# A change to a kernel

A Trainium2 kernel in raw Bass. Each change is traced through the code before it is run; then its result is given, and at the end why.

## The inputs

From the reference program:

~~~python
D_MODEL = 1024
BATCH = 1
SEQ = 512
DEPTH = 2
N_EVEN = (DEPTH + 1) // 2
N_ODD = DEPTH // 2
HG_HEADS = 4
HG_DK = 128
HG_DV = 128
HG_WIDTH = HG_HEADS * HG_DK
HG_CHUNK = 32
CV_CH = D_MODEL - HG_HEADS * HG_DV
CV_K = 31
IN_COLS = 4 * HG_WIDTH + 2 * CV_CH
POOL_WINDOWS = (2, 4, 8, 16)
POOL_GROUPS = len(POOL_WINDOWS)
POOL_CH = D_MODEL // POOL_GROUPS
MEM_LEN = 256
XA_HEADS = 4
XA_DH = D_MODEL // XA_HEADS
D_FF = -(-(8 * D_MODEL) // (3 * 256)) * 256
ALPHA = (2 * DEPTH) ** 0.25
BETA = (8 * DEPTH) ** -0.25
LN_EPS = 1e-5
RMS_EPS = 1e-6
N_A_LAYERS = DEPTH // 2
N_B_LAYERS = DEPTH - N_A_LAYERS
GLA_HEADS = 4
GLA_KEY_DIM = D_MODEL // 2
GLA_VAL_DIM = D_MODEL
GLA_HK = GLA_KEY_DIM // GLA_HEADS
GLA_HV = GLA_VAL_DIM // GLA_HEADS
GLA_GATE_RANK = 16
GLA_GATE_NORM = 16.0
GLA_CHUNK = 64
A_PROJ = 2 * GLA_KEY_DIM + 2 * GLA_VAL_DIM + GLA_GATE_RANK
SWA_HEAD_DIM = 64
SWA_Q_HEADS = D_MODEL // SWA_HEAD_DIM
SWA_GROUP = 8
SWA_KV_HEADS = SWA_Q_HEADS // SWA_GROUP
def setup_inputs(seed=0):
    out = dict(first_inputs(seed))
    for name, value in second_inputs(seed + 1).items():
        if name != "x":
            out[name + "_2"] = value
    return out
def setup_inputs(seed=0):
    import zlib
    import numpy as np
    out = dict(_drawn_inputs(seed))
    spreads = {}
    factors = {'lb_param': 4.502,
     'mem_ln_g': 8.0,
     'mem_ln_b': 3.469,
     'hg_norm_g': 8.0,
     'cv_b': 5.804,
     'cv_ln_g': 8.0,
     'cv_ln_b': 8.0,
     'pool_scale': 6.3,
     'a_onorm_2': 4.872,
     'kv_norm_2': 8.0,
     'b_sinks_2': 35.172,
     'ln_mlp_2': 3.784,
     'ln_final_2': 7.449}
    for name, (base, spread) in spreads.items():
        noise = np.random.default_rng([zlib.crc32(name.encode()), seed]).standard_normal(out[name].shape)
        drawn = base * np.exp(spread * noise) if base else spread * noise
        out[name] = __import__('jax').numpy.asarray(drawn.astype(out[name].dtype))
    for name, factor in factors.items():
        out[name] = (out[name] * factor).astype(out[name].dtype)
    return out
~~~

## The kernel

This version passes the check below. Parts that the changes do not touch are left out, as marked.

~~~python
import math
from contextlib import ExitStack
import numpy as np
import concourse.bass as bass
from concourse import mybir
F32 = mybir.dt.float32
F32R = mybir.dt.float32r
U32 = mybir.dt.uint32
ACT = mybir.ActivationFunctionType
ALU = mybir.AluOpType
AX = mybir.AxisListType
D, T, P = 1024, 512, 128
KT = D // P
TT = T // P
MEM = 256
MT = MEM // P
# ... lines 17 to 20 left out
HEADS = 4
# ... lines 22 to 31 left out
UNITS = {}
N_UNITS = 0
for _name, _n in STAGES:
    UNITS[_name] = N_UNITS
# ... lines 36 to 82 left out
FILL = {}
def side(n):
    return (n + (n > UNITS["skv"])) % 2
def plan_banks():
    used, full = [0] * 8, [0] * 8
    def fill(key, bank, unit=None):
        FILL[key] = (bank, used[bank], 0, unit, full[bank] + 1, 0)
        used[bank] += 1
        full[bank] += unit is None
# ... lines 92 to 95 left out
        for key, b, unit in fills:
# ... lines 97 to 102 left out
    def pair(stage, j):
        n = UNITS[stage] + j
        fill((stage, j, 0), 2 * side(n))
        fill((stage, j, 1), 2 * side(n) + 1, n)
# ... lines 107 to 117 left out
    def gla():
        for h in range(HEADS + 1):
# ... lines 120 to 122 left out
            for head in (0, 1) if h == 0 else (h + 1,):
                if head < HEADS:
                    fill(("gla", "scores", head), 4)
                    fill(("gla", "kend", head), 5)
            if h < HEADS:
                fill(("gla", "o", h, 0), 6)
# ... lines 129 to 152 stand in the diff
                step(j - 2)
            pair(stage, j)
        for s in range(2, steps):
# ... lines 156 to 204 left out
            c += k + 1
        for f in downs(name, "last", c):
            fill(*f)
# ... lines 208 to 214 stand in the diff
            pairs("mixo", 4)
        else:
            def pool_values(g):
# ... lines 218 to 269 left out
SUMMED = 2
POOL_TILES = 4 * KT
HG_FILLER = [("mk0", j) for j in range(4)] + [("mv0", j) for j in range(4)]
# ... lines 273 to 281 left out
        self.eng, self.sem, self.n, self.i, self.per = eng, sem, 0, None, 0
    def step(self, ins):
        ins.then_inc(self.sem, 1)
        self.n += 1
        return self.n
    def wait(self, n=None):
        self.eng.wait_ge(self.sem, at(self.i, self.per, self.n if n is None else n))
# ... lines 289 to 297 left out
    def next(self, name, k=1):
        self.n[name] = self.n.get(name, 0) + k
        self.eng.wait_ge(self.sems[name], self.n[name])
    def skip(self, name, k):
        self.n[name] = self.n.get(name, 0) + k
SIGNALS = [
    "first_hi", "first_lo",
    "x_hi",
    "tile_ready",
# ... lines 307 to 330 left out
def build(nc, x, mem, params, consts, table, w_gk2, sinks, w, out):
    scratch = nc.dram_tensor("rel_scratch", [16, P, 384], F32, kind="Internal").ap()
    with ExitStack() as ctx:
        def sb(stack, name, shape, dt=F32):
            return stack.enter_context(nc.sbuf_tensor(name, shape, dt))
        def new_sem(name):
            return ctx.enter_context(nc.semaphore(name))
        sem = {n: new_sem(n) for n in SIGNALS}
# ... lines 339 to 352 left out
        ident = sb(ctx, "ident", [P, P])
        ones = sb(ctx, "ones", [P, P])
# ... lines 355 to 362 left out
        rsum = sb(ctx, "rsum", [P, 2, TT])
        rsnk = sb(ctx, "rsnk", [P, 2, TT])
        rinv = sb(ctx, "rinv", [P, 2, TT])
        hdec = sb(ctx, "hdec", [P, 2, 16])
        hmask = gmask = sb(ctx, "mask", [P, P])
        nskb = sb(ctx, "nskb", [P, 16])
        eps = sb(ctx, "eps", [P, 1])
# ... lines 370 to 376 left out
        kend_hg = sb(alias, "kend_hg", [P, KT, T])[:, KT // 2:, :]
# ... lines 378 to 381 left out
        sum_x = sb(ctx, "sum_x", [P, T])
        sum_q = sb(ctx, "sum_q", [P, T])
        sq = sb(ctx, "sq", [P, 2, T])
        vh1 = sb(alias, "vh1", [P, D], F32R)
        alias.close()
        mean = sb(ctx, "mean", [P, T])
        rstd = sb(ctx, "rstd", [P, T])
# ... lines 389 to 391 left out
        mk = sb(first, "mk", [P, KT, MEM])
        vl0 = sb(alias, "vl0", [P, MT * D], F32R)
        alias.close()
        mv = sb(first, "mv", [P, MT * D])
        mixer = ExitStack()
        hb = sb(mixer, "hb", [P, HEADS, T])
        hk = sb(mixer, "hk", [P, HEADS, T])
        hq = sb(mixer, "hq", [P, HEADS, T])
# ... lines 400 to 406 stand in the diff
        mixer.close()
        mk1 = sb(first, "mk1", [P, KT, MEM])
        vl1 = sb(alias, "vl1", [P, MT * D], F32R)
# ... lines 410 to 468 left out
        bias = sb(swa_mem, "bias", [P, 16, 2 * P])
# ... lines 470 to 478 left out
        def bank(key):
            return banks[FILL[key][0]]
        def wait_full(eng, key, i=None):
            b, _, _, unit, n, per = FILL[key]
            if unit is None:
                eng.wait_ge(bank_full[b], at(i, per, n))
            else:
                eng.wait_ge(unit_used, at(i, per, unit + 1))
        def wait_free(eng, key, i=None):
            b, n, per = FILL[key][:3]
            if n:
                eng.wait_ge(bank_free[b], at(i, per, n))
        def wait_drained(eng, key, i=None):
            b, n, per = FILL[key][:3]
            eng.wait_ge(bank_free[b], at(i, per, n + 1))
        def free(ins, key):
            ins.then_inc(bank_free[FILL[key][0]], 1)
        def col(name, k=0):
            c = COL[name] + k
            return prm[:, c:c + 1]
        LN_TAIL = {"mixn0": "mix", "mixn1": "mix", "xan0": "xa", "xan1": "xa", "ffnn0": "ffn", "ffnn1": "ffn"}
        def pair_keys(stage, n=4):
# ... lines 501 to 573 left out
        def _(pe):
            seen = Seen(pe, sem)
            def mm(dst, a, b, start, stop):
                return pe.matmul(dst, a, b, start=start, stop=stop)
# ... lines 578 to 581 left out
            def full(ins, key):
                b, _, _, unit, _, _ = FILL[key]
                ins.then_inc(bank_full[b] if unit is None else unit_used, 1)
# ... lines 585 to 589 left out
                seen.next("tile_ready")
# ... lines 591 to 693 left out
            def mem_src(k):
                return memh[:, k, :], meml[:, k, :]
            def filler(stage):
                for j in range(2):
                    if stage[:2] == "mk":
# ... lines 699 to 787 stand in the diff
                    wait_free(pe, ("gla", "scores", h))
                    for t in range(TT):
                        a = slice(t * P, (t + 1) * P)
                        last = mm(bank(("gla", "scores", h))[:, a], gk[:, h, a], gq[:, h, a], True, True)
                    full(last, ("gla", "scores", h))
                    wait_free(pe, ("gla", "kend", h))
# ... lines 794 to 797 left out
                def within_chunks(h, half):
                    key = ("gla", "o", h, half)
                    wait_free(pe, key)
                    for s in range(2):
                        t = 2 * half + s
                        mm(bank(key)[:, s * 2 * P:(s + 1) * 2 * P], sum_x[:, t * P:(t + 1) * P],
                           gv[:, t, h * 2 * P:(h + 1) * 2 * P], s == 0, False)
                def state_steps(h, t):
                    for c in range(2):
                        if 2 * t + c == 2 * TT - 1:
                            continue
                        key = ("gla", "ds", h, 2 * t + c)
                        wait_free(pe, key)
                        r = slice(64 * c, 64 * c + 64)
                        full(mm(bank(key)[:, 0:2 * P], kT[r, t * P:(t + 1) * P],
                                gv[r, t, h * 2 * P:(h + 1) * 2 * P], True, True), key)
                def across_chunks(h, t):
                    key = ("gla", "o", h, t // 2)
                    for c in range(2):
# ... lines 817 to 819 left out
                        wait_drained(pe, ("gla", "ds", h, i - 1))
# ... lines 821 to 824 left out
                def feature_major(h):
                    for half in range(2):
                        wait_drained(pe, ("gla", "o", h, half))
                    for d in range(2):
                        key = ("gla", "oT", h, d)
                        wait_free(pe, key)
                        for t in range(TT):
                            last = pe.transpose(bank(key)[:, t * P:(t + 1) * P], osc[:, t, d * P:(d + 1) * P], ident[:, :])
                        full(last, key)
# ... lines 834 to 981 left out
            feature_unit("q", 1)
            token_half("v", 0, 0, xtile, TT)
            token_half("v", 0, 1, xtile, TT)
# ... lines 985 to 991 stand in the diff
                    pe.wait_ge(w_lo_ready, c + 1)
                    for m in range(2):
                        wait_free(pe, ("mixo", j, m))
                for k in tiles:
                    if ready:
                        ready(k)
                    for m in range(2):
                        last = mm3(bank(("mixo", j, m))[:, :], weights(c, k * 256 + m * P, P), xtile(k), k == 0, k == KT - 1)
# ... lines 1000 to 1005 stand in the diff
            mixed(0, range(4, KT), tile_ready)
            mixed(1, range(4, KT))
            feature_unit("mixo", 2)
# ... lines 1009 to 1145 left out
                    half_unit("sq", 1 + it // 4, it // 2 % 2, range(4 * (it % 2), 4 * (it % 2) + 4), ytile)
# ... lines 1147 to 1194 left out
            feature_unit("sq", 0, ytile, ready=tile_and_sums("r2"))
# ... lines 1196 to 1212 left out
        def _(act):
            seen = Seen(act, sem)
            steps = Tally(act, act_steps)
            def give(ins, name):
                ins.then_inc(sem[name], 1)
# ... lines 1218 to 1230 left out
            def drain(key, dst, src, func=ACT.Copy, i=None, **kw):
                wait_full(act, key, i)
                free(act.activation(dst, src, func, **kw), key)
            def drain_pair(stage, j, dst, n=T, func=ACT.Copy, **kw):
                for m in range(2):
                    drain((stage, j, m), dst(m), bank((stage, j, m))[:, 0:n], func, **kw)
# ... lines 1237 to 1240 left out
            def high(k, src, scale=None, dst=None):
                kw = {} if scale is None else {"scale": scale}
                give(act.activation((xh if dst is None else dst)[:, k, :], src, ACT.Copy, **kw), "x_hi")
# ... lines 1244 to 1247 left out
            def root_mean_square(key, n):
                wait_full(act, key)
                free(act.activation(rstd[:, :], bank(key)[:, :], ACT.Ln, scale=1.0 / n, bias=eps[:, :]), key)
                wait_drained(act, key)
                give(act.activation(rstd[:, :], rstd[:, :], ACT.Exp, scale=-0.5), "rstd_ready")
# ... lines 1253 to 1320 left out
            def chunks(name, final_squares=True):
# ... lines 1322 to 1326 left out
                def up(tag, c, chunk, i=None):
                    if not (gate and tag == "first"):
                        split_hi(c + 1, i, per)
                    if gate:
                        for m in range(2):
                            key = (name, tag, "g", m)
                            drain(key, sil[:, m, :], bank(key)[:, :], ACT.Silu, i)
                        split_hi(c + 2, i, per)
                    for m in range(2):
# ... lines 1336 to 1338 left out
                        else:
                            act.wait_ge(sem["hf_ready"], at(i, 4, 2 * (base - 2 * FFN_CHUNKS + chunk) + m + 1))
# ... lines 1341 to 1362 left out
                for k in range(KT):
                    wait_drained(act, (name, "last", "d", k))
                    if name == "mlp0":
                        high(k, xs[:, k, :], col("kvn", k))
                    else:
# ... lines 1368 to 1437 stand in the diff
                    if h == 0:
                        seen.next("b_ready", HEADS)
                    if h:
                        seen.next("kq_ready")
                        wait_full(act, ("gla", "kend", h - 1))
                    give(act.activation(geb[:, :], gb[:, h, :], ACT.Exp, scale=1.0 / 16.0), "eb_ready")
                    give(act.activation(genb[:, :], gb[:, h, :], ACT.Exp, scale=-1.0 / 16.0), "eb_ready")
                def scaled_rows(h, half):
# ... lines 1446 to 1448 left out
                    for s in range(2):
                        t = 2 * half + s
                        last = act.activation(osq[:, s, :], bank(key)[:, s * 2 * P:(s + 1) * 2 * P], ACT.Square,
                                              accum_out=rsum[:, h % 2, t:t + 1])
                    steps.step(last)
                    steps.wait()
                    steps.step(act.activation(r, rsum[:, h % 2, 2 * half:2 * half + 2], ACT.Ln, scale=1.0 / (2 * P), bias=eps[:, :]))
                    steps.wait()
                    steps.step(act.activation(r, r, ACT.Exp, scale=-0.5))
                    steps.wait()
# ... lines 1459 to 1463 left out
                def outputs(h):
                    for d in range(2):
                        wait_drained(act, ("gla", "oT", h, d))
                        high(2 * h + d, mh[:, h % 2, d, :])
                prepare(0)
                last_values()
                for h in range(HEADS):
                    drain(("gla", "kend", h), kT[:, :], bank(("gla", "kend", h))[:, :])
# ... lines 1472 to 1487 left out
            def cross_attention(l):
                name = f"xa{l}"
                def step(h):
# ... lines 1491 to 1499 left out
                    if h < HEADS:
                        seen.next("rowmax_ready")
                        for t in range(TT):
                            key = (name, "s", h, t // 2)
                            last = act.activation(pr[:, h % 2, t, :], bank(key)[:, (t % 2) * MEM:(t % 2 + 1) * MEM], ACT.Exp,
                                                  bias=rmax[:, h % 2, t:t + 1], accum_out=rsum[:, h % 2, t:t + 1])
# ... lines 1506 to 1523 left out
            act.activation(w_hi[:, 0, UNIT // 2:], w_raw[:, 0, UNIT // 2:], ACT.Copy).then_inc(w_hi_ready, 1)
            for k in range(4, KT):
                if k % 2 == 0:
                    act.wait_ge(x_loaded[k // 2 + 1], 16)
# ... lines 1528 to 1534 stand in the diff
            split_hi(U + 2)
            split_hi(U + 3)
            drain_pair("ag1", 0, lambda m: cacc[:, 2 + m, :], func=ACT.Sigmoid)
# ... lines 1538 to 1556 left out
            drain_pair("q", 0, lambda m: hq[:, m, :])
# ... lines 1558 to 1562 left out
            steps.wait()
            give(act.activation(memh[:, :, :].rearrange("p k t -> p (k t)"), mk[:, :, :].rearrange("p k t -> p (k t)"), ACT.Copy), "memn_ready")
            drain_pair("q", 1, lambda m: hq[:, 2 + m, :])
# ... lines 1566 to 1568 left out
            def values_out():
                for t in range(TT):
                    drain(("v", 0, t), hv[:, t, :], bank(("v", 0, t))[:, :])
            split_hi(UNITS["v"] + 1)
            split_hi(UNITS["v"] + 2)
            def conv_squares():
# ... lines 1575 to 1582 stand in the diff
                steps.step(act.activation(cacc[:, k, :], cacc[:, k, :], ACT.Silu, scale=col("cv_g", k), bias=col("cv_lb", k)))
                steps.wait()
                high(4 + k, cacc[:, k, :])
            act.preload_act_table_set("natural_log_exp_and_others")
            residual(pair_keys("mixo"), UNITS["mixo"], 4, None, first=1)
            for l in range(2):
# ... lines 1589 to 1591 left out
                queries_ahead(lambda j: j and split_hi(UNITS[f"xq{l}"] + j + 1),
                              lambda j: drain_pair(f"xq{l}", j, lambda m: qf[:, 2 * j + m, :], scale=0.0625),
# ... lines 1594 to 1600 left out
                if l == 0:
                    n = UNITS[FILLER["ffnn0"]] + 2
                    seen.skip("tile_ready", POOL_TILES)
                    def values_out(g):
                        for half in range(2):
                            key = ("pool", "z", g, half)
                            drain(key, zt[:, g, 2 * half:2 * half + 2, :],
                                  bank(key)[:, :].rearrange("p (t n) -> p t n", t=2))
                    def scaled(k):
                        seen.next("tile_ready")
# ... lines 1611 to 1725 left out
        def _(dve):
# ... lines 1727 to 1729 left out
            def give(ins, name):
                ins.then_inc(sem[name], 1)
                made[name] = made.get(name, 0) + 1
# ... lines 1733 to 1749 left out
            def rest(k, src, gain=None, hi=None, lo=None):
                h, l = (xh if hi is None else hi)[:, k, :].bitcast(F32), (xl if lo is None else lo)[:, k, :]
                seen.next("x_hi")
                if gain is None:
                    return dve.tensor_tensor(l, src, h, ALU.subtract)
                return dve.scalar_tensor_tensor(l, src, gain, h, ALU.mult, ALU.subtract)
# ... lines 1756 to 1766 left out
            def add_to_sums(k, has_mean, x_at, tiles=KT, late=SUMMED):
                if k == 0 or k >= tiles - late:
                    return
                if has_mean:
                    add_to_sum_x(k, x_at)
                add_to_sum_q(k, tiles, late)
# ... lines 1773 to 1796 left out
                            give(rest(k, xs[:, k, :], col(gain, k), yh, yl), "tile_ready")
                        sums_behind(k, keys, has_mean, 0 if gain else 1)
                    for k in () if not gain or j == n_units - 1 else (2 * j, 2 * j + 1):
                        give(rest(k, xs[:, k, :], col(gain, k), yh, yl), "tile_ready")
# ... lines 1801 to 1860 left out
                give(rest(k, xs[:, k, :]), "tile_ready")
# ... lines 1862 to 1932 left out
            def conv_taps(pair):
                done = [0, 0]
                for j in range(TAPS):
                    for m in range(2):
# ... lines 1937 to 1939 left out
                        if j == 0:
                            ins = dve.tensor_scalar(a, u, wj, col("cv_b", ct), ALU.mult, ALU.add)
                        else:
                            dve.wait_ge(dve_steps, done[m])
                            ins = dve.scalar_tensor_tensor(a, u, wj, a, ALU.mult, ALU.add)
# ... lines 1945 to 1949 left out
            conv = {"it": iter(())}
            def taps(n):
# ... lines 1952 to 2051 stand in the diff
                def prepare(h):
                    dec = hdec[:, h % 2, 0:8]
                    seen.next("eb_ready", 2)
# ... lines 2055 to 2057 left out
                    steps.wait()
# ... lines 2059 to 2061 left out
                def state_steps(h, t):
                    for c in range(2):
# ... lines 2064 to 2067 left out
                        src = bank(key)[:, 0:2 * P]
                        to = gs[:, ((i + 1) % 8) * 2 * P:((i + 1) % 8 + 1) * 2 * P]
# ... lines 2070 to 2072 left out
                        else:
                            wait_drained(dve, ("gla", "ds", h, i - 1))
# ... lines 2075 to 2082 left out
                def outputs(h):
                    for d in range(2):
                        give(rest(2 * h + d, mh[:, h % 2, d, :]), "tile_ready")
                def masked_scores(h):
                    key = ("gla", "scores", h)
                    wait_full(dve, key)
                    free(dve.copy_predicated(sum_x[:, :].rearrange("p (t s) -> p t s", t=TT),
                                             gmask[:, :].bitcast(U32).unsqueeze(1).broadcast_to([P, TT, P]),
                                             bank(key)[:, :].rearrange("p (t s) -> p t s", t=TT)), key)
# ... lines 2092 to 2110 left out
            def cross_attention(l):
                name = f"xa{l}"
                def step(h, unit=None):
# ... lines 2114 to 2131 left out
                    if h < HEADS:
# ... lines 2133 to 2138 left out
                        steps.wait()
# ... lines 2140 to 2154 left out
                give(rest(k, xs[:, k, :]), "tile_ready")
# ... lines 2156 to 2158 left out
                give(rest(k, xs[:, k, :]), "tile_ready")
            dve.wait_ge(w_hi_ready, 1)
            first_rest(slice(UNIT // 2, UNIT)).then_inc(w_lo_ready, 1)
            for k in range(4, KT):
                give(rest(k, xs[:, k, :]), "tile_ready")
# ... lines 2164 to 2166 left out
            steps.wait()
            steps.step(dve.tensor_tensor(lbm[:, :], lbm[:, :], lbp[:, 2, :], ALU.max))
            steps.wait()
# ... lines 2170 to 2172 left out
            steps.wait()
            steps.step(dve.tensor_tensor(lbm[:, :], lbm[:, :], lbs[:, 2, :], ALU.add))
            steps.wait()
            steps.step(dve.reciprocal(lbm[:, :], lbm[:, :]))
            steps.wait()
            steps.step(dve.tensor_tensor(lb0[:, :], lbs[:, 0, :], lbm[:, :], ALU.mult))
# ... lines 2179 to 2185 stand in the diff
                    wait_full(dve, key)
                    wait_drained(dve, (gates, 0, m))
# ... lines 2188 to 2190 left out
            def memory_sums():
# ... lines 2192 to 2195 left out
                steps.wait()
# ... lines 2197 to 2200 left out
                steps.wait()
# ... lines 2202 to 2235 left out
            steps.wait()
# ... lines 2237 to 2250 left out
                wait_drained(dve, ("q", j, 1))
            dve.wait_ge(hmask_loaded, 16)
            def clear_kpad():
# ... lines 2254 to 2261 stand in the diff
            residual(pair_keys("mixo"), UNITS["mixo"], 4, True, ALPHA, first=1)
            for l in range(2):
                stage = FILLER[f"mixn{l}"]
# ... lines 2265 to 2488 left out
~~~

## The check

Each version is built for the chip and then run in the instruction-level simulator with its race detector on. The run must end, and the outputs must be finite and agree with the reference within bounds. A version can fail by a data race, a semaphore race, a deadlock, NaN or inf, wrong values, a read of memory that it has not written, or a refusal by the build. The simulator fills memory that was never written with NaN and refuses most reads of bytes that still belong to an earlier tile.

## Change 1, to the kernel above

~~~diff
--- before.py
+++ after.py
@@ -129,24 +129,28 @@
                 fill(("gla", "o", h, 1), 7)
                 for i in range(2 * TT - 1):
                     fill(("gla", "ds", h, i), i % 4)
-    def linear_attention(name, filler):
+    def recurrence():
         for h in range(HEADS):
-            fill((name, "scores", h), 4)
-            fill((name, "kend", h), 5)
-            if filler and filler[2 * h][0] == "mk0":
-                pair(*filler[2 * h])
-            elif filler:
+            if h == 0:
+                fill(("hg", "scores", 0), 4)
+                fill(("hg", "kend", 0), 5)
+            fill(("hg", "o", h), 6 + h % 2)
+            fill(("hg", "ds", h, 0), 4)
+            fill(("hg", "ds", h, 1), 5)
+            if h < 2:
+                pair("mk0", 2 * h)
+            else:
                 token_pair("mv0", h - 2, MT)
             if h:
-                fill((name, "ssq", h - 1), 6 + (h - 1) % 2)
-            fill((name, "o", h, 0), 6 + h % 2)
-            fill((name, "ds", h, 0), 4)
-            fill((name, "ds", h, 1), 5)
-            if filler and filler[2 * h + 1][0] == "mk0":
-                pair(*filler[2 * h + 1])
-            fill((name, "ds", h, 2), 4)
-            fill((name, "ds", h, 3), 5)
-        fill((name, "ssq", HEADS - 1), 6 + (HEADS - 1) % 2)
+                fill(("hg", "oT", h - 1), 6 + (h - 1) % 2)
+            fill(("hg", "ds", h, 2), 4)
+            fill(("hg", "ds", h, 3), 5)
+            if h < 2:
+                pair("mk0", 2 * h + 1)
+            if h + 1 < HEADS:
+                fill(("hg", "scores", h + 1), 4)
+                fill(("hg", "kend", h + 1), 5)
+        fill(("hg", "oT", HEADS - 1), 4)
     def queries_ahead(stage, step, steps):
         for j in range(4):
             if j >= 2:
@@ -208,7 +212,7 @@
     pairs("ag0", 1), pairs("a0", 1), pairs("ag1", 1), pairs("f", 2)
     norm("memn")
     pairs("g", 2), pairs("a1", 1), pairs("q", 2), token_pair("v", 0, TT)
-    linear_attention("hg", HG_FILLER)
+    recurrence()
     norm("cvn")
     for l in range(2):
         if l == 0:
@@ -400,7 +404,7 @@
         hv = sb(mixer, "hv", [P, TT, HEADS * P])
         hg = sb(mixer, "hg", [P, HEADS, T])
         cacc = sb(mixer, "cacc", [P, 4, T])
-        hs = sb(mixer, "hs", [P, 8 * P])
+        hs = sb(mixer, "hs", [P, 15 * P])
         heb = sb(mixer, "heb", [P, T])
         henb = sb(mixer, "henb", [P, T])
         cu = sb(mixer, "cu", [P, 2, TAPS - 1 + T])
@@ -699,89 +703,73 @@
                         feature_unit(stage, j, mem_src, MEM)
                     else:
                         token_half(stage, 0, j, mem_src, MT)
-            def linear_attention(name, chunk, q, k, states, kend, kpad, v_at, dv, filler):
-                cpt = P // chunk
-                slots = 8
-                w_ = dv * P
+            def recurrence():
                 def unit(j):
-                    if filler:
-                        stage, jj = filler[j]
-                        if stage == "mk0":
-                            feature_unit(stage, jj, mem_src, MEM)
-                        else:
-                            token_half(stage, jj // 2, jj % 2, mem_src, MT)
-                def square_sum(h):
-                    key = (name, "ssq", h)
-                    seen.next("osq_ready")
-                    wait_free(pe, key)
-                    for d in range(dv):
-                        last = mm(bank(key)[:, :], ones[:, :], sq[:, 1 - d, :], d == 0, d == dv - 1)
-                    full(last, key)
+                    stage, jj = HG_FILLER[j]
+                    if stage == "mk0":
+                        feature_unit(stage, jj, mem_src, MEM)
+                    else:
+                        token_half(stage, jj // 2, jj % 2, mem_src, MT)
                 def open_head(h):
                     seen.next("kq_ready")
-                    wait_free(pe, (name, "scores", h))
+                    wait_free(pe, ("hg", "scores", h))
                     for t in range(TT):
                         a = slice(t * P, (t + 1) * P)
-                        last = mm(bank((name, "scores", h))[:, a], k[:, h, a], q[:, h, a], True, True)
-                    full(last, (name, "scores", h))
-                    wait_free(pe, (name, "kend", h))
+                        last = mm(bank(("hg", "scores", h))[:, a], hk[:, h, a], hq[:, h, a], True, True)
+                    full(last, ("hg", "scores", h))
+                    wait_free(pe, ("hg", "kend", h))
                     for t in range(TT):
                         a = slice(t * P, (t + 1) * P)
-                        last = pe.transpose(bank((name, "kend", h))[:, a], kend[:, a], ident[:, :])
-                    full(last, (name, "kend", h))
+                        last = pe.transpose(bank(("hg", "kend", h))[:, a], henb[:, a], ident[:, :])
+                    full(last, ("hg", "kend", h))
+                def within_chunks(h):
+                    wait_drained(pe, ("hg", "scores", h))
+                    wait_free(pe, ("hg", "o", h))
+                    for t in range(TT):
+                        a = slice(t * P, (t + 1) * P)
+                        mm(bank(("hg", "o", h))[:, a], sum_x[:, a], hv[:, t, h * P:(h + 1) * P], t == 0, False)
+                def state_steps(h, t):
+                    key = ("hg", "ds", h, t)
+                    wait_free(pe, key)
+                    for c in range(4 if t < TT - 1 else 3):
+                        last = mm(bank(key)[:, c * P:(c + 1) * P], kend_hg[:, t, c * P:(c + 1) * P],
+                                  hv[:, t, h * P:(h + 1) * P], True, True)
+                    full(last, key)
+                def across_chunks(h):
+                    key = ("hg", "o", h)
+                    for t in range(TT):
+                        wait_drained(pe, ("hg", "ds", h, t))
+                        for c in range(4):
+                            i = 4 * t + c
+                            if i == 0:
+                                continue
+                            last = mm(bank(key)[32 * c:32 * c + 32, t * P:(t + 1) * P], hq[:, h, i * 32:(i + 1) * 32],
+                                      hs[:, (i - 1) * P:i * P], False, t == TT - 1)
+                    full(last, key)
+                def feature_major(h):
+                    key = ("hg", "oT", h)
+                    wait_drained(pe, ("hg", "o", h))
+                    wait_free(pe, key)
+                    for t in range(TT):
+                        a = slice(t * P, (t + 1) * P)
+                        last = pe.transpose(bank(key)[:, a], rstd[:, a], ident[:, :])
+                    full(last, key)
+                open_head(0)
                 for h in range(HEADS):
-                    open_head(h)
+                    within_chunks(h)
+                    wait_drained(pe, ("hg", "kend", h))
+                    state_steps(h, 0)
+                    state_steps(h, 1)
                     unit(2 * h)
                     if h:
-                        square_sum(h - 1)
-                    wait_drained(pe, (name, "scores", h))
-                    for d in range(dv):
-                        wait_free(pe, (name, "o", h, d))
-                        for t in range(TT):
-                            a = slice(t * P, (t + 1) * P)
-                            mm(bank((name, "o", h, d))[:, a], v_at(t, h * w_ + d * P, P), sum_x[:, a], t == 0, False)
-                    wait_drained(pe, (name, "kend", h))
-                    def state_steps(t):
-                        key = (name, "ds", h, t)
-                        wait_free(pe, key)
-                        for c in range(cpt):
-                            if t * cpt + c == T // chunk - 1:
-                                break
-                            last = mm(bank(key)[:, c * w_:(c + 1) * w_], kpad[:, t, c * P:(c + 1) * P],
-                                      v_at(t, h * w_, w_), True, True)
-                        full(last, key)
-                    def across_chunks(t):
-                        wait_drained(pe, (name, "ds", h, t))
-                        for c in range(t * cpt, (t + 1) * cpt):
-                            if c == 0:
-                                continue
-                            a = slice(c * chunk, (c + 1) * chunk)
-                            for d in range(dv):
-                                s = (c % slots) * w_ + d * P
-                                end = c == T // chunk - 1
-                                last = mm(bank((name, "o", h, d))[:, a], states[:, s:s + P], q[:, h, a], False, end)
-                                if end:
-                                    full(last, (name, "o", h, d))
-                        if t == 1 and filler:
-                            last.then_inc(sem["inter_done"], 1)
-                    if filler:
-                        state_steps(0)
-                        state_steps(1)
-                        unit(2 * h + 1)
-                        across_chunks(0)
-                        state_steps(2)
-                        across_chunks(1)
-                        state_steps(3)
-                    else:
-                        for t in range(TT):
-                            state_steps(t)
-                        across_chunks(0)
-                        across_chunks(1)
-                    across_chunks(2)
-                    across_chunks(3)
-                if filler:
-                    square_sum(HEADS - 1)
-                return square_sum
+                        feature_major(h - 1)
+                    state_steps(h, 2)
+                    state_steps(h, 3)
+                    unit(2 * h + 1)
+                    if h + 1 < HEADS:
+                        open_head(h + 1)
+                    across_chunks(h)
+                return feature_major
             def gated_attention():
                 def open_head(h):
                     seen.next("kq_ready")
@@ -985,7 +973,7 @@
             pe.wait_ge(ident_loaded, 16)
             seen.next("mem_ready")
             wait_drained(pe, ("v", 0, 3))
-            linear_attention("hg", 32, hq, hk, hs, henb, kend_hg, lambda t, c, n: hv[:, t, c:c + n], 1, HG_FILLER)
+            last_of_mixer = recurrence()
             def mixed(j, tiles, ready=None):
                 c = UNITS["mixo"] + j
                 if tiles[0] == 0:
@@ -1000,6 +988,7 @@
                         if k == KT - 1:
                             full(last, ("mixo", j, m))
             mixed(0, range(0, 3), tile_ready)
+            last_of_mixer(HEADS - 1)
             layer_norm_sums("cvn", lambda k: cacc[:, k, :], lambda k: pe.wait_ge(sem["conv_ready"], k + 1), 4, all_tiles=True)
             mixed(0, range(3, 4), tile_ready)
             mixed(1, range(0, 4))
@@ -1368,70 +1357,71 @@
                         square(k, xs[:, k, :])
                         if name == "ffn1" and k == KT - 2:
                             split_hi(UNITS["gq"])
-            def linear_attention(name, chunk, b_, eb, kend, kpad, scale, dv, out_tile, filler, last_values, before_last=None):
+            def recurrence():
                 def prepare(h):
                     if h == 0:
                         seen.next("b_ready", HEADS)
                     if h:
                         seen.next("kq_ready")
-                        wait_full(act, (name, "kend", h - 1))
-                    give(act.activation(eb[:, :], b_[:, h, :], ACT.Exp, scale=scale), "eb_ready")
-                    give(act.activation(kend[:, :], b_[:, h, :], ACT.Exp, scale=-scale), "eb_ready")
+                        wait_full(act, ("hg", "kend", h - 1))
+                    give(act.activation(heb[:, :], hb[:, h, :], ACT.Exp), "eb_ready")
+                    give(act.activation(henb[:, :], hb[:, h, :], ACT.Exp, scale=-1.0), "eb_ready")
                 def unit(j):
-                    if filler:
-                        stage, jj = filler[j]
-                        c = UNITS[stage] + jj
-                        split_hi(c + 1)
-                        if stage == "mk0":
-                            drain_pair(stage, jj, lambda m: mk[:, 2 * jj + m, :], MEM)
-                        else:
-                            for t in range(MT * (jj % 2)):
-                                f = t * D + jj // 2 * T
-                                drain((stage, jj // 2, t), mv[:, f:f + T], bank((stage, jj // 2, t))[:, :])
-                def finish(h):
-                    root_mean_square((name, "ssq", h), dv * P)
-                def outputs(h):
-                    for d in range(dv):
-                        seen.next("y_ready")
-                        high(dv * h + d, out_tile(h, d))
-                prepare(0)
-                last_values()
-                seen.next("kpad_ready")
-                for h in range(HEADS):
-                    key = (name, "kend", h)
+                    stage, jj = HG_FILLER[j]
+                    c = UNITS[stage] + jj
+                    split_hi(c + 1)
+                    if stage == "mk0":
+                        drain_pair(stage, jj, lambda m: mk[:, 2 * jj + m, :], MEM)
+                    else:
+                        for t in range(MT * (jj % 2)):
+                            f = t * D + jj // 2 * T
+                            drain((stage, jj // 2, t), mv[:, f:f + T], bank((stage, jj // 2, t))[:, :])
+                def padded_keys(h):
+                    key = ("hg", "kend", h)
                     wait_full(act, key)
-                    for c in range(P // chunk):
-                        r = slice(c * chunk, (c + 1) * chunk)
-                        last = act.activation(kpad[r, :, c * P:(c + 1) * P],
+                    for c in range(4):
+                        r = slice(c * 32, (c + 1) * 32)
+                        last = act.activation(kend_hg[r, :, c * P:(c + 1) * P],
                                               bank(key)[r, :].rearrange("p (t n) -> p t n", t=TT), ACT.Copy)
                     free(last, key)
+                def scaled_rows(h):
+                    key = ("hg", "o", h)
+                    r = rinv[:, h % 2, :]
+                    wait_full(act, key)
+                    for t in range(TT):
+                        a = slice(t * P, (t + 1) * P)
+                        last = act.activation(mean[:, a], bank(key)[:, a], ACT.Square, accum_out=rsum[:, h % 2, t:t + 1])
+                    steps.step(last)
+                    steps.wait()
+                    steps.step(act.activation(r, rsum[:, h % 2, :], ACT.Ln, scale=1.0 / P, bias=eps[:, :]))
+                    steps.wait()
+                    steps.step(act.activation(r, r, ACT.Exp, scale=-0.5))
+                    steps.wait()
+                    for t in range(TT):
+                        a = slice(t * P, (t + 1) * P)
+                        last = act.activation(rstd[:, a], bank(key)[:, a], ACT.Copy, scale=rinv[:, h % 2, t:t + 1])
+                    free(last, key)
+                def outputs(h):
+                    seen.next("y_ready")
+                    high(h, hq[:, h, :])
+                prepare(0)
+                values_out()
+                seen.next("kpad_ready")
+                padded_keys(0)
+                for h in range(HEADS):
                     unit(2 * h)
-                    if h >= 2 and not filler:
-                        outputs(h - 2)
-                    if h and filler:
-                        finish(h - 1)
+                    if h:
+                        outputs(h - 1)
                     if h + 1 < HEADS:
                         prepare(h + 1)
                     else:
                         seen.next("kq_ready")
-                    if h and not filler:
-                        finish(h - 1)
-                    if h and filler:
-                        outputs(h - 1)
                     unit(2 * h + 1)
-                    for d in range(dv):
-                        wait_full(act, (name, "o", h, d))
-                        last = act.activation(sq[:, 1 - d, :], bank((name, "o", h, d))[:, :], ACT.Square)
-                    give(last, "osq_ready")
-                    for d in range(dv):
-                        drain((name, "o", h, d), out_tile(h, d), bank((name, "o", h, d))[:, :])
-                if filler:
-                    split_hi(UNITS["mixo"] + 1)
-                else:
-                    outputs(HEADS - 2)
-                finish(HEADS - 1)
-                if before_last:
-                    before_last()
+                    if h + 1 < HEADS:
+                        padded_keys(h + 1)
+                    scaled_rows(h)
+                split_hi(UNITS["mixo"] + 1)
+                conv_squares()
                 outputs(HEADS - 1)
             def gated_attention(last_values):
                 def prepare(h):
@@ -1528,7 +1518,7 @@
                 high(k, xs[:, k, :])
             seen.next("lbd_ready")
             give(act.activation(lbs[:, :, :], lbs[:, :, :], ACT.Exp), "lbe_ready")
-            sga = hs[:, :].rearrange("p (m t) -> p m t", m=2)
+            sga = hs[:, 0:2 * T].rearrange("p (m t) -> p m t", m=2)
             U = UNITS["ag0"]
             split_hi(U + 1)
             drain_pair("ag0", 0, lambda m: sga[:, m, :], func=ACT.Sigmoid)
@@ -1575,8 +1565,7 @@
                 for k in range(4):
                     seen.next("conv_ready")
                     square(k, cacc[:, k, :])
-            linear_attention("hg", 32, hb, heb, henb, kend_hg, 1.0, 1, lambda h, d: hq[:, h, :], HG_FILLER,
-                             values_out, conv_squares)
+            recurrence()
             mean_stats("cvn", 512)
             for k in range(4):
                 seen.next("zn_ready")
@@ -1952,100 +1941,73 @@
                 for _ in range(n):
                     if next(conv["it"], 0) == 0:
                         return
-            def linear_attention(name, chunk, q, k, b_, eb, kend, mask, states, dv, out_tile, gate_at, gain_at, filler, after_first=None, before_last=None):
-                cpt = P // chunk
-                nch = T // chunk
-                slots = 8
-                w_ = dv * P
+            def recurrence():
                 def prepare(h):
-                    dec = hdec[:, h % 2, 0:nch]
+                    dec = hdec[:, h % 2, :]
                     seen.next("eb_ready", 2)
-                    dve.tensor_tensor(q[:, h, :], q[:, h, :], eb[:, :], ALU.mult)
-                    steps.step(dve.tensor_copy(dec, eb[:, :].rearrange("p (c t) -> p c t", t=chunk)[:, :, chunk - 1]))
-                    steps.step(dve.tensor_tensor(k[:, h, :], k[:, h, :], kend[:, :], ALU.mult))
+                    dve.tensor_tensor(hq[:, h, :], hq[:, h, :], heb[:, :], ALU.mult)
+                    steps.step(dve.tensor_copy(dec, heb[:, :].rearrange("p (c t) -> p c t", t=32)[:, :, 31]))
+                    steps.step(dve.tensor_tensor(hk[:, h, :], hk[:, h, :], henb[:, :], ALU.mult))
                     steps.wait()
-                    give(dve.tensor_tensor(kend[:, :].rearrange("p (c t) -> p c t", t=chunk),
-                                           k[:, h, :].rearrange("p (c t) -> p c t", t=chunk),
-                                           dec.unsqueeze(2).broadcast_to([P, nch, chunk]), ALU.mult), "kq_ready")
+                    give(dve.tensor_tensor(henb[:, :].rearrange("p (c t) -> p c t", t=32),
+                                           hk[:, h, :].rearrange("p (c t) -> p c t", t=32),
+                                           dec.unsqueeze(2).broadcast_to([P, 16, 32]), ALU.mult), "kq_ready")
                 def unit(j):
-                    if filler:
-                        stage, jj = filler[j]
-                        split_lo(UNITS[stage] + jj + 1)
+                    stage, jj = HG_FILLER[j]
+                    split_lo(UNITS[stage] + jj + 1)
+                def masked_scores(h):
+                    key = ("hg", "scores", h)
+                    wait_full(dve, key)
+                    free(dve.copy_predicated(sum_x[:, :].rearrange("p (t s) -> p t s", t=TT),
+                                             hmask[:, :].bitcast(U32).unsqueeze(1).broadcast_to([P, TT, P]),
+                                             bank(key)[:, :].rearrange("p (t s) -> p t s", t=TT)), key)
                 def state_steps(h, t):
-                    key = (name, "ds", h, t)
-                    dec = hdec[:, h % 2, :]
+                    key = ("hg", "ds", h, t)
                     wait_full(dve, key)
-                    n = min(cpt, nch - 1 - t * cpt)
-                    for c in range(n):
-                        i = t * cpt + c
-                        src = bank(key)[:, c * w_:(c + 1) * w_]
-                        to = states[:, ((i + 1) % slots) * w_:((i + 1) % slots + 1) * w_]
-                        if t == 2 and c == n - 1 and nch > slots:
-                            seen.next("inter_done")
+                    for i in range(4 * t, min(4 * t + 4, 4 * TT - 1)):
+                        src, to = bank(key)[:, i % 4 * P:(i % 4 + 1) * P], hs[:, i * P:(i + 1) * P]
                         if i == 0:
                             ins = dve.tensor_copy(to, src)
                         else:
-                            ins = dve.scalar_tensor_tensor(to, states[:, (i % slots) * w_:(i % slots + 1) * w_],
-                                                           dec[:, i:i + 1], src, ALU.mult, ALU.add)
-                        if c == n - 1:
+                            ins = dve.scalar_tensor_tensor(to, hs[:, (i - 1) * P:i * P], hdec[:, h % 2, i:i + 1], src,
+                                                           ALU.mult, ALU.add)
+                        if i % 4 == 3 or i == 4 * TT - 2:
                             free(ins, key)
                             wait_drained(dve, key)
                         else:
                             steps.step(ins)
                             steps.wait()
                 def normed(h):
-                    seen.next("rstd_ready")
-                    for d in range(dv):
-                        o = out_tile(h, d)
-                        steps.step(dve.tensor_tensor(o, o, rstd[:, :], ALU.mult))
-                        steps.wait()
-                        give(dve.scalar_tensor_tensor(o, o, gain_at(h, d), gate_at(h, d), ALU.mult, ALU.mult), "y_ready")
+                    key = ("hg", "oT", h)
+                    wait_full(dve, key)
+                    dve.scalar_tensor_tensor(hq[:, h, :], bank(key)[:, :], col("hg_g", h), hg[:, h, :],
+                                             ALU.mult, ALU.mult).then_inc(sem["y_ready"], 1)
+                    made["y_ready"] = made.get("y_ready", 0) + 1
                 def outputs(h):
-                    for d in range(dv):
-                        give(rest(dv * h + d, out_tile(h, d)), "tile_ready")
+                    give(rest(h, hq[:, h, :]), "tile_ready")
                 prepare(0)
-                if after_first:
-                    after_first()
+                clear_kpad()
+                taps(6)
+                masked_scores(0)
                 for h in range(HEADS):
-                    key = (name, "scores", h)
-                    wait_full(dve, key)
-                    free(dve.copy_predicated(sum_x[:, :].rearrange("p (t s) -> p t s", t=TT),
-                                             mask.bitcast(U32).unsqueeze(1).broadcast_to([P, TT, P]),
-                                             bank(key)[:, :].rearrange("p (t s) -> p t s", t=TT)), key)
-                    if h == 0:
-                        taps(10)
                     unit(2 * h)
                     taps(2)
-                    if h >= 2 and not filler:
-                        outputs(h - 2)
-                    taps(2)
-                    if h + 1 < HEADS and not filler:
-                        prepare(h + 1)
                     state_steps(h, 0)
-                    if h and filler:
-                        normed(h - 1)
                     state_steps(h, 1)
-                    if h and filler:
-                        outputs(h - 1)
-                    if not filler:
-                        state_steps(h, 2)
-                        state_steps(h, 3)
-                        if h:
-                            normed(h - 1)
-                        continue
                     if h + 1 < HEADS:
                         prepare(h + 1)
+                    taps(3)
+                    if h:
+                        normed(h - 1)
+                        outputs(h - 1)
                     state_steps(h, 2)
                     state_steps(h, 3)
                     unit(2 * h + 1)
-                    taps(3)
-                if filler:
-                    taps(2)
-                else:
-                    outputs(HEADS - 2)
+                    taps(4)
+                    if h + 1 < HEADS:
+                        masked_scores(h + 1)
                 taps(99)
-                if before_last:
-                    before_last()
+                add_to_sums(1, False, lambda k: cacc[:, k, :], 4)
                 normed(HEADS - 1)
                 outputs(HEADS - 1)
             def gated_attention():
@@ -2179,7 +2141,7 @@
             steps.wait()
             steps.step(dve.tensor_scalar(lb1[:, :], lb0[:, :], -1.0, 1.0, ALU.mult, ALU.add))
             split_lo(UNITS["ag0"] + 1)
-            sga = hs[:, :].rearrange("p (m t) -> p m t", m=2)
+            sga = hs[:, 0:2 * T].rearrange("p (m t) -> p m t", m=2)
             def conv_input(stage, gates, src):
                 for m in range(2):
                     key = (stage, 0, m)
@@ -2254,8 +2216,7 @@
                 taps(4)
                 wait_full(dve, ("v", 0, 3))
                 give(dve.memset(kend_hg, 0.0), "kpad_ready")
-            linear_attention("hg", 32, hq, hk, hb, heb, henb, hmask[:, :], hs, 1, lambda h, d: hq[:, h, :],
-                             lambda h, d: hg[:, h, :], lambda h, d: col("hg_g", h), HG_FILLER, clear_kpad, lambda: add_to_sums(1, False, lambda k: cacc[:, k, :], 4))
+            recurrence()
             own("conv_ready")
             split_lo(UNITS["mixo"] + 1)
             normalise("cvn", 512, lambda k: cacc[:, k, :], 4, lambda k: give(rest(4 + k, cacc[:, k, :]), "tile_ready"))
~~~

### Trace

**1. Hunks in the diff's order.**
- Plan: `recurrence()` replaces `linear_attention`. `ssq` fills go, and `("hg","oT",h)` fills arrive on banks 6/7 (bank 4 for the last head). Scores and kend of head h+1 are planned at the end of head h.
- The call in the plan follows the new name.
- SBUF: `hs` grows from 8·P to 15·P fp32, which is 3584 B more per partition.
- PE: o becomes time-major in one bank, with `across_chunks` on 32-row slices and `feature_major` transposing `rstd`. `square_sum` and the `inter_done` increment go.
- PE tail: `last_of_mixer(HEADS - 1)` runs before the cvn sums.
- ACT: `padded_keys`, `scaled_rows` (`mean`, `rsum`, `rinv`, `rstd`) and `outputs` behind `y_ready`.
- `sga` takes `hs[:, 0:2*T]`, on both ACT and DVE.
- DVE: `prepare`, `masked_scores`, `state_steps` on 15 states, and `normed` reading the oT bank.

**2. Plan order against PE order, bank by bank.**
Bank 4 is planned as scores0, ds(0,0), ds(0,2), scores1, and so on. PE runs `open_head(0)`, `state_steps(0,0)`, `(0,2)`, `open_head(1)`, which is the same order. Bank 6 is planned o0, oT0 (in trip 1), o2, oT2; bank 7 is planned o1, oT1, o3. PE issues `within_chunks(h)` and later `feature_major(h-1)`, so the orders agree. Filler also agrees: h=0 takes mk0 0 and 1, h=1 takes mk0 2 and 3, and h=2,3 take the two `mv0` token pairs.

**3. Accumulation in the o bank.**
`within_chunks` starts only at t=0. By the Trainium skill's PSUM page that first matmul clears the bits of the whole bank in the quadrants written, here all four. Trips t=1..3 therefore overwrite 128 fresh columns each. `across_chunks` writes rows 32c to 32c+31 with start False, so it adds onto set bits; its start partitions 0/32/64/96 are legal column tiles. Chunk i uses `hs[:, (i-1)*P:i*P]`, the state that `state_steps` writes at index i-1. For i=15 that is columns 14·P to 15·P, the last slot of the enlarged `hs`.

**4. Does head h+1 overwrite `hs`, `sum_x` or `kend_hg` too soon?**
DVE writes `hs[:, 0:P]` for head 1 after `wait_full` on ds(1,0). That is a PE matmul issued after `across_chunks(0)`, and matmuls complete in program order. `masked_scores(1)` waits for scores1, which comes after `within_chunks(0)` on PE. `padded_keys(1)` waits for kend1, which PE fills after `state_steps(0,3)`. These three are ordered.

**5. `rstd` as carrier of the scaled rows.**
`feature_major(h)` opens with `wait_drained(pe, ("hg", "o", h))`, which the last scaled copy frees. `scaled_rows(h+1)` waits for o(h+1), and PE finishes that after `feature_major(h)`. Between the Square, Ln, Exp and Copy steps on ACT stand `steps.wait()` lines.

**6. Trip h=0 across engines.**
ACT: `prepare(0)` gives eb_ready 1 and 2, followed by `values_out`, `padded_keys(0)` and `unit(0)`. There is no `outputs`, and `prepare(1)` follows after kq_ready 1 and kend0 full, giving eb_ready 3 and 4. DVE: `prepare(0)` gives kq_ready 1, then come `masked_scores(0)`, the first two state steps, and `prepare(1)` on eb_ready 4. PE gets scores1 and kend1 out on kq_ready 2. ACT runs `padded_keys(1)` and `scaled_rows(0)`. Nothing blocks in this trip.

**7. Trip h=1: can ACT and DVE both advance?**
ACT runs `unit(2)`, then `if h: outputs(h - 1)`, which is `outputs(0)`, beginning `seen.next("y_ready")`. Only after that does it reach `prepare(2)`, which issues the two Exp activations that give eb_ready 5 and 6.

DVE runs `unit(2)`, `taps(2)`, `state_steps(1,0)` and `state_steps(1,1)`, then `prepare(2)`, whose line is `seen.next("eb_ready", 2)`: it waits for 6. `normed(0)`, the instruction with `.then_inc(sem["y_ready"], 1)`, stands after `prepare(h + 1)` and `taps(3)` on the same queue.

So ACT waits for y_ready from `normed(0)`, DVE must first pass `prepare(2)`, and that needs ACT's Exp pair behind the y_ready wait. The removed ACT code had `prepare(h + 1)` ahead of `outputs(h - 1)` on the filler path, and the removed DVE code had `normed(h - 1)` ahead of `prepare(h + 1)`. Either order would break the cycle; the new pair has neither.

**8. Could something else raise y_ready or eb_ready?**
In the printed mixer code y_ready comes only from `normed`, one per head, and eb_ready only from ACT's `prepare`. `Seen.next` raises its target by one per call, so spare increments would be needed to pass early. The omitted lines hold the earlier stages; none printed leaves such a surplus. The cycle stands.

**9. Is the oT bank given back?**
`normed` increments y_ready only; its lines contain no `free(..., key)`. `fill` counts every fill in `used`, so o(2) on bank 6 waits for a `bank_free[6]` value that includes oT(0). o(0) is freed by `scaled_rows(0)`, oT(0) by no printed line. Were step 7 passed, PE would block in `within_chunks(2)` at `wait_free`, and ACT's `outputs(1)` behind it. This is a second, later hang in the same code.

**10. Remaining places.**
`sga` on the first 2·T columns has the size it had (8·P = 1024 = 2·T). `rinv[:, h%2, :]` and `rsum[:, h%2, :]` are both [P, 4]. `normed` has one PSUM tensor input, as VectorE requires. In the tail, `last_of_mixer` precedes the cvn sums on PE, so `mean_stats` rewrites `rstd` after the transposes. The SBUF total cannot be formed from the printed lines, and 3584 B is modest.

**11. Weighing.**
The first fault met is the ACT/DVE cycle in head 1 (step 7); it depends on program order alone, so it holds on every schedule. The missing bank release (step 9) would stop head 2 in any case. No race or wrong value was found earlier in the order. The forecast is a deadlock.

Verdict before the run: it deadlocks (chance of passing: 3 in 100).

### Result

The version deadlocked.

~~~text
DeadlockException: Deadlock detected!
simulate(): machine quiescent with 18 timeline(s) still parked — deadlock:
  core 0 I-1098: parked on SemWait { wait: SyncWait { sync_type: semaphore, id: 122, ant_name: Some("kq_ready"), wait_mode: sem_ge_imm, wait_value: Some(3), wait_reg: None }, receive_overhead_ns: 12 }
  core 0 I-122: parked on SemWait { wait: SyncWait { sync_type: semaphore, id: 167, ant_name: Some("unit_used"), wait_mode: sem_ge_imm, wait_value: Some(37), wait_reg: None }, receive_overhead_ns: 8 }
  core 0 I-12303: parked on SemWait { wait: SyncWait { sync_type: semaphore, id: 166, ant_name: Some("w_lo_ready"), wait_mode: sem_ge_reg, wait_value: None, wait_reg: Some("SP_tmp_68") }, receive_overhead_ns: 0 }
  core 0 I-7593: parked on SemWait { wait: SyncWait { sync_type: semaphore, id: 125, ant_name: Some("y_ready"), wait_mode: sem_ge_imm, wait_value: Some(1), wait_reg: None }, receive_overhead_ns: 8 }
  core 0 I-9713: parked on SemWait { wait: SyncWait { sync_type: semaphore, id: 121, ant_name: Some("eb_ready"), wait_mode: sem_ge_imm, wait_value: Some(6), wait_reg: None }, receive_overhead_ns: 7 }
[cut]
~~~

## Trying a fix

Step 7 found the cycle: `y_ready` 1 is ACT's `outputs(0)`, `eb_ready` 6 DVE's `prepare(2)`, `kq_ready` 3 PE's `open_head(2)`. Step 9's missing release sits behind it. The repair issues ACT's `prepare` first and makes the release of the oT bank the signal.

~~~diff
--- before.py
+++ after.py
@@ -1403,5 +1403,5 @@
                     free(last, key)
                 def outputs(h):
-                    seen.next("y_ready")
+                    wait_drained(act, ("hg", "oT", h))
                     high(h, hq[:, h, :])
                 prepare(0)
@@ -1411,10 +1411,10 @@
                 for h in range(HEADS):
                     unit(2 * h)
-                    if h:
-                        outputs(h - 1)
                     if h + 1 < HEADS:
                         prepare(h + 1)
                     else:
                         seen.next("kq_ready")
+                    if h:
+                        outputs(h - 1)
                     unit(2 * h + 1)
                     if h + 1 < HEADS:
@@ -1981,7 +1981,6 @@
                     key = ("hg", "oT", h)
                     wait_full(dve, key)
-                    dve.scalar_tensor_tensor(hq[:, h, :], bank(key)[:, :], col("hg_g", h), hg[:, h, :],
-                                             ALU.mult, ALU.mult).then_inc(sem["y_ready"], 1)
-                    made["y_ready"] = made.get("y_ready", 0) + 1
+                    free(dve.scalar_tensor_tensor(hq[:, h, :], bank(key)[:, :], col("hg_g", h), hg[:, h, :],
+                                                  ALU.mult, ALU.mult), key)
                 def outputs(h):
                     give(rest(h, hq[:, h, :]), "tile_ready")
~~~

`prepare(2)` on ACT needs only `kq_ready` 2 and a full kend(1), both supplied in trip 0, so DVE reaches `normed(0)`. Its release lets ACT read `hq` and PE refill bank 6; the last head's release does the same for bank 4. Later releases of these banks follow refills that waited for the counted ones. The risk is a left-out user of `y_ready`, or a fault beyond the mixer that the deadlock hid; both look small. Chance of passing: 85 in 100.

The patched version passed the check.

The run confirms that the patched order and the counted oT releases end both waits; the patched version was not run on a chip. The patch cures the faults and keeps the new recurrence. It gives up the placing of ACT's `outputs(h - 1)` ahead of `prepare(h + 1)`, and the mixer's separate `y_ready` signal, whose work the bank release now does. The pass shows that no left-out user of `y_ready` blocks. No run tested the reorder or the release alone, and the printed lines show no further place to mend.

## Why change 1 failed

The deciding rule comes from the code: an in-order queue cannot reach an increment that stands behind its own unmet wait. A chip would hang too; the Trainium skill's hang-debugging page names unsatisfiable semaphore waits as a cause. The kernel before the change had `prepare` ahead of `outputs` on ACT and `normed` ahead of `prepare` on DVE.

The second fault has its rule in `fill`: every planned fill counts in `used`, so a later fill of the bank needs a `free` for each earlier one.

The trace in hindsight. The forecast was right, and steps 7 and 9 hold. One clause of step 8 is false: `Seen.next` raises its target by `k`, which is one only by default, and DVE's `eb_ready` call passes 2, as step 7 counts it. The verdict does not rest on that clause.

Step 8 rested partly on left-out lines; the parked values settle that no surplus increment let either wait through. Step 10 left the SBUF total open; the version reached the simulator, so the build accepted the space. Step 9's second hang was not reached in the failing run; the patched version removes it together with the first, so no run shows it by itself. The pass also supports steps 3 to 5, within the simulator only.

To carry over. When a pipelined loop is reordered on any engine, write out each queue's waits and increments for each kind of trip, above all the first where both the look-ahead `prepare` and the look-behind `outputs` run, and check that no cycle forms. Also give every planned PSUM fill that a later fill of its bank waits on a matching free.
